# A change to a kernel

A Trainium2 kernel in raw Bass. Each change is traced through the code before it is run; then its result is given, and at the end why.

## The inputs

From the reference program:

~~~python
D_MODEL = 1024
BATCH = 1
SEQ = 1024
DEPTH = 1
N_Q_HEADS = 8
N_KV_HEADS = 2
HEAD_DIM = 64
GQA_GROUP = N_Q_HEADS // N_KV_HEADS
ATTN_WIDTH = N_Q_HEADS * HEAD_DIM
KV_WIDTH = N_KV_HEADS * HEAD_DIM
WINDOW = 128
BLOCK = 128
N_BUCKETS = 32
MAX_DISTANCE = 128
POOL_WINDOWS = (2, 4, 8, 16)
N_POOL_GROUPS = len(POOL_WINDOWS)
POOL_WIDTH = D_MODEL // 2
POOL_GROUP_DIM = POOL_WIDTH // N_POOL_GROUPS
MIX_WIDTH = ATTN_WIDTH + POOL_WIDTH
IN_WIDTH = ATTN_WIDTH + 2 * KV_WIDTH + POOL_WIDTH
D_FF = 2816
MACARON_WEIGHT = 0.5
PLE_DIM = 256
EPS = 1e-6
NEG_INF = -1e30
kernel_name = "hybrid_swa_sink_pool_macaron_ple"
_drawn_inputs = setup_inputs
def setup_inputs(seed: int = 0) -> dict:
    key = jax.random.key(seed)
    ks = jax.random.split(key, 24)
    f32 = jnp.float32
    def nrm(k, shape, scale):
        return jax.random.normal(k, shape, f32) * scale
    def gain(k, shape):
        return 1.0 + 0.05 * jax.random.normal(k, shape, f32)
    L = DEPTH
    return {
        "x": nrm(ks[0], (BATCH, SEQ, D_MODEL), 1.0),
        "p": nrm(ks[1], (DEPTH, BATCH, SEQ, PLE_DIM), 1.0),
        "ffn1_norm": gain(ks[2], (L, D_MODEL)),
        "ffn1_w_gu": nrm(ks[3], (L, D_MODEL, 2 * D_FF), D_MODEL ** -0.5),
        "ffn1_w_down": nrm(ks[4], (L, D_FF, D_MODEL), D_FF ** -0.5),
        "mix_norm": gain(ks[5], (L, D_MODEL)),
        "w_in": nrm(ks[6], (L, D_MODEL, IN_WIDTH), D_MODEL ** -0.5),
        "q_norm": gain(ks[7], (L, HEAD_DIM)),
        "k_norm": gain(ks[8], (L, HEAD_DIM)),
        "rel_bias": nrm(ks[9], (N_BUCKETS, N_Q_HEADS), 0.5),
        "sinks": nrm(ks[10], (L, N_Q_HEADS), 1.0),
        "pool_w": nrm(ks[11], (L, N_POOL_GROUPS, POOL_GROUP_DIM, POOL_GROUP_DIM), POOL_GROUP_DIM ** -0.5),
        "pool_scale": gain(ks[12], (L, POOL_WIDTH)),
        "w_out": nrm(ks[13], (L, MIX_WIDTH, D_MODEL), MIX_WIDTH ** -0.5),
        "ffn2_norm": gain(ks[14], (L, D_MODEL)),
        "ffn2_w_gu": nrm(ks[15], (L, D_MODEL, 2 * D_FF), D_MODEL ** -0.5),
        "ffn2_w_down": nrm(ks[16], (L, D_FF, D_MODEL), D_FF ** -0.5),
        "ple_norm": gain(ks[17], (L, D_MODEL)),
        "ple_w_gate": nrm(ks[18], (L, D_MODEL, D_MODEL), D_MODEL ** -0.5),
        "ple_b_gate": nrm(ks[19], (L, D_MODEL), 0.02),
        "ple_w_proj": nrm(ks[20], (L, PLE_DIM, D_MODEL), PLE_DIM ** -0.5),
        "ple_post_norm": gain(ks[21], (L, D_MODEL)),
    }
def setup_inputs(seed=0):
    import zlib
    import numpy as np
    out = dict(_drawn_inputs(seed))
    spreads = {}
    factors = {'ffn1_norm': 2.8,
     'q_norm': 8.0,
     'k_norm': 8.0,
     'sinks': 178.351,
     'ffn2_norm': 3.611,
     'ple_norm': 25.298,
     'ple_b_gate': 62.304,
     'ple_post_norm': 9.432,
     'rel_bias': 3.211,
     'pool_scale': 4.248}
    for name, (base, spread) in spreads.items():
        noise = np.random.default_rng([zlib.crc32(name.encode()), seed]).standard_normal(out[name].shape)
        drawn = base * np.exp(spread * noise) if base else spread * noise
        out[name] = __import__('jax').numpy.asarray(drawn.astype(out[name].dtype))
    for name, factor in factors.items():
        out[name] = (out[name] * factor).astype(out[name].dtype)
    return out
~~~

## The kernel

This version passes the check below. Parts that the changes do not touch are left out, as marked.

~~~python
import math
from contextlib import ExitStack
import numpy as np
import concourse.bass as bass
from concourse import mybir
F32 = mybir.dt.float32
F32R = mybir.dt.float32r
ACT = mybir.ActivationFunctionType
ALU = mybir.AluOpType
P = 128
D_MODEL = 1024
SEQ = 1024
# ... lines 13 to 25 left out
KT = D_MODEL // P
KH = KT // 2
PT_TILES = PLE_DIM // P
HALF = SEQ // 2
NB = SEQ // P
HB = NB // 2
HPK = N_Q_HEADS // N_KV_HEADS
NG = len(POOL_WINDOWS)
HALO = max(POOL_WINDOWS)
FT = D_FF // P
FH = FT // 2
UNIT = KT * P
SKEW = 3 * P
C_G = {"ffn1": 0, "mix": 8, "ffn2": 16, "ple": 24, "post": 32}
C_BGATE, C_PSCALE, C_QN, C_KN, C_SINK, C_EPS, C_EPSQ = 40, 48, 52, 53, 54, 62, 63
N_SMALL = 64
C_GAIN = [C_G["ffn1"], C_G["mix"], C_G["ffn2"], C_G["ple"]]
K_ID, K_ONES, K_BLK, K_RC = 0, P, 2 * P, 3 * P
N_CONST = K_RC + NG * HALO
W_PROJ, W_IN, N_IN = 0, 2, 10
W_OUT = W_IN + N_IN
W_GATE = W_OUT + KT
# ... lines 48 to 50 left out
SLOTS = 4
LAG = 5
P1, P2, Q6, Q7, Q5, Q4, Q3 = range(7)
# ... lines 54 to 56 left out
QUADS = FT
# ... lines 58 to 67 left out
TR = 10
# ... lines 69 to 91 left out
TOK1_ORDER = [4, 5, 6, 7, 0, 1, 2, 3]
# ... lines 93 to 95 left out
NET = 8
# ... lines 97 to 162 left out
U_QUAD = (3, 4)
GQ = KT // 2
# ... lines 165 to 168 left out
GATE_UNITS = [("p", j) for j in range(GQ)] + [("a", j) for j in range(GQ)] + [("b", j) for j in range(GQ)]
GATE_UNITS += [("c", 0), ("c", 1)]
UNIT_PART = {P1: ("p", 0), P2: ("p", 1), Q6: ("a", 0), Q4: ("a", 1), Q7: ("b", 0), Q5: ("b", 1)}
def gate_part(s, j):
    if s == Q3:
        return GATE_UNITS.index(("c", j // 2)), j % 2
    kind, half = UNIT_PART[s]
    return GATE_UNITS.index((kind, j)), half
# ... lines 177 to 185 stand in the diff
GATE_S_AT = {x: i for i, x in enumerate(GATE_S)}
TOK1_POS = {k: i for i, k in enumerate(TOK1_ORDER)}
# ... lines 188 to 194 stand in the diff
def freed_table():
    kinds = {"e": 0, "act": 0, "lo": 0, "res": RES_FFN}
# ... lines 197 to 217 left out
def program(nc, xT, pT, units, gu, wd, poolw, small, const, onehot, rel, band_row, band, hl, e_dram, actc, wdc, x1, out):
    with ExitStack() as ctx:
# ... lines 220 to 223 left out
        def place(name, shape, at, dt=F32):
            assert base <= at and at + size_of(shape) <= limit, (name, at, limit)
            return nc.alloc_sbuf_tensor_at(name, list(shape), dt, offset=at)
        KB = 1024
        r0 = base
        s_at = r0 + 32 * KB
        r2 = s_at + 112 * KB
        extra_at = r2 + 64 * KB
# ... lines 232 to 241 left out
        x_sb = place("x_sb", (P, KT, SEQ), r0)
# ... lines 243 to 249 left out
        ab, bb, cb = s_at, s_at + 32 * KB, s_at + 64 * KB
        h_hi = [place(f"h_hi{a}", (P, KT, HALF), (ab, bb)[a], F32R) for a in (0, 1)]
        h_lo = [place(f"h_lo{a}", (P, KT, HALF), (ab, bb)[a] + 16 * KB, F32R) for a in (0, 1)]
# ... lines 253 to 276 left out
        hn_at = [cb + 44 * KB + 2 * KB * i for i in (0, 1)]
        hn = [place(f"hn{i}", (P, HALF), hn_at[i]) for i in (0, 1)]
        raw = [place(f"raw{i}", (P, 2 * UNIT), r2 + 8 * KB * i) for i in (0, 1)]
        def t_at(i):
            return r2 + 16 * KB + 4 * KB * i
        def t_slot(n):
            return (n + 2) % TR
        t_f = [place(f"t_f{i}", (P, 4 * P), t_at(i)) for i in range(TR)]
        t_lo = [place(f"t_lo{i}", (P, 4 * P), t_at(i), F32R) for i in range(TR)]
# ... lines 286 to 292 stand in the diff
        dn_lo = [place(f"dn_lo{i}", (P, 2 * HALF), ring_at[i], F32R) for i in range(RING)]
        dn_hi = [place(f"dn_hi{i}", (P, 2 * HALF), ring_at[i] + 4 * KB, F32R) for i in range(RING)]
        dp = [place(f"dp{d}", (P, HALF), t_at(8) + 2 * KB * d) for d in range(KH)]
        acc_at, rstd_at, g0_at = (r3, r3 + 4 * KB), (r3 + 2 * KB, r3 + 6 * KB), (r3 + 8 * KB, extra_at)
# ... lines 297 to 302 stand in the diff
        ub_at = r2 + 16 * KB
        ub = place("ub", (P, NG, UB), ub_at)
# ... lines 305 to 336 left out
        e_root = [place(f"e_root{a}", (P, HALF), bb + 2 * KB * a) for a in (0, 1)]
        hf = [place("h0_f", (P, KT, HALF), r2 + 40 * KB), place("h1_f", (P, KT, HALF), r2)]
        gs_hi = {Q7: place("gq7_hi", (P, KH, HALF), r2 + 16 * KB, F32R), Q6: place("gq6_hi", (P, KH, HALF), r2 + 32 * KB, F32R),
                 Q5: place("gq5_hi", (P, KH, HALF), ab, F32R), Q3: place("gq3_hi", (P, KH, HALF), ab + 8 * KB, F32R)}
        gs_lo = {Q7: place("gq7_lo", (P, KH, HALF), r2 + 24 * KB, F32R), Q6: place("gq6_lo", (P, KH, HALF), r2 + 56 * KB, F32R),
                 Q5: place("gq5_lo", (P, KH, HALF), ab + 16 * KB, F32R), Q3: place("gq3_lo", (P, KH, HALF), ab + 24 * KB, F32R)}
        def gs_source(s, kk):
# ... lines 344 to 357 stand in the diff
        ones = const_sb[:, K_ONES:K_ONES + P]
        blockones = const_sb[:, K_BLK:K_BLK + P]
        NEGM, SM, ES, DEN, RCP, MX = range(6)
        def col(c):
            return small_sb[:, c:c + 1]
        def tok(a):
            return slice(a * HALF, (a + 1) * HALF)
        def plain(ap):
            return ap.bitcast(F32)
# ... lines 367 to 392 left out
        def sem(name):
            return ctx.enter_context(nc.semaphore(name))
# ... lines 395 to 399 left out
        unit_in, unit_hi, unit_lo, unit_out = sem("unit_in"), sem("unit_hi"), sem("unit_lo"), sem("unit_out")
        w_in = [sem(f"w_in{i}") for i in range(SLOTS)]
# ... lines 402 to 406 left out
        rel_one, band_made, band_copied = sem("rel_one"), sem("band_made"), sem("band_copied")
        band_row_out, band_out = sem("band_row_out"), sem("band_out")
# ... lines 409 to 418 stand in the diff
        std_made, rstd_made = sem("std_made"), sem("rstd_made")
        h_normed, h_rounded, h_split = sem("h_normed"), sem("h_rounded"), sem("h_split")
# ... lines 421 to 425 left out
        act_made, act_mixed, act_out = sem("act_made"), sem("act_mixed"), sem("act_out")
# ... lines 427 to 440 left out
        y_made, y_out = sem("y_made"), sem("y_out")
        freed_sem = {"e": e_copied, "act": main_copied, "lo": pool_split, "res": res_added}
        def copied(step):
            kind, value = FREED[MAIN_AT[step]]
            assert kind == "act"
            return value
        def h_count(nrm, k):
            return KT * H_AT[nrm] + (TOK1_POS[k] if nrm == 7 else k) + 1
        def gate_count(s, j):
# ... lines 450 to 466 stand in the diff
            return (KT - 1) * nrm + i
        def gu_count(ph, q, s):
# ... lines 469 to 495 left out
        def dn_count(ph, j, k, d=KH - 1):
# ... lines 497 to 517 left out
        def _(sp):
            def unit_load(n):
# ... lines 520 to 529 left out
                sp.dma_start(plain(w_lo[s][:, :]), hl[mix_unit(n) - W_IN][:, UNIT:2 * UNIT]).then_inc(w_in[s], 16)
            def split_load(u):
                if u:
                    sp.wait_ge(unit_out, 32 * u)
                if u < U_GATE0:
                    sp.dma_start(unit_f[:, :], units[W_IN + u]).then_inc(unit_in, 16)
                    return
                kind, j = GATE_UNITS[u - U_GATE0]
                one, two = slice(0, UNIT // 2), slice(UNIT // 2, UNIT)
                first, second = units[W_GATE + 2 * j], units[W_GATE + 2 * j + 1]
                if kind == "p":
# ... lines 541 to 554 stand in the diff
                sp.dma_start(hl[u][:, UNIT:2 * UNIT], plain(unit_low[:, :])).then_inc(unit_out, 16)
            def mix_unit(n):
                return unit_of(MIXU[n - U_MIX]) if n < U_GATE else W_GATE + n - U_GATE
# ... lines 558 to 591 left out
            def e_piece(n):
# ... lines 593 to 603 left out
                sp.dma_start(e_part[d > 0][:, :], e_dram[a, :, d, :]).then_inc(e_back, 16)
            def e_parts(a):
                sp.wait_ge(e_added, (a + 1) * (KT - 1))
                sp.dma_start(e_dram[a, :, KT, :], e_part[0][:, :]).then_inc(e_parted, 16)
            def ffn(ph, first_units):
                for q in (0, 1):
                    sp.wait_ge(t_split, t_count(ph, 4 * q + 3))
# ... lines 611 to 618 stand in the diff
                    if q % 2 == 0:
                        act_store(ph, q // 2 - 1)
                    n = q - E_QUAD
                    if ph == 0 and n in (KT, 2 * KT):
# ... lines 623 to 629 stand in the diff
                        sp.dma_start(band, band_row.unsqueeze(1).to_broadcast([N_Q_HEADS, P, SKEW])).then_inc(band_out, 16)
                    if q == QUADS - 1:
                        ring_load(ph, 4)
                    if q + 3 < QUADS:
                        sp.wait_ge(t_split, t_count(ph, GU_AT[(q + 1, Q3)]))
                        quad_load(ph, q + 3)
                ring_load(ph, 5)
                for i in range(RING, STEPS):
                    if RING + 1 <= i <= RING + len(LAST):
                        last_store(ph, i - RING - 1)
                    if i == FH + 1:
# ... lines 641 to 643 left out
                        sp.wait_ge(act_made, (ph + 1) * 2 * QUADS)
# ... lines 645 to 647 left out
                    if ph == 0 and E_LOAD <= i < E_LOAD + 2:
# ... lines 649 to 651 left out
                        sp.dma_start(e_root[i - E_LOAD][:, :], e_dram[i - E_LOAD, :, KT, :]).then_inc(e_root_in, 16)
# ... lines 653 to 659 stand in the diff
                        if ph == 0:
                            sp.wait_ge(x_step, ph * XS + 3 * KH)
                            skewed = bass.AP(tensor=band.tensor, offset=P - 1,
# ... lines 663 to 682 stand in the diff
            def pj_load(i):
                s, c = pj_part(i)
                sp.dma_start(pj_raw[s][:, c], units[W_PROJ + s][:, c]).then_inc(pj_in[i], 16)
            for k in range(PT_TILES):
                sp.dma_start(p_raw[:, k, tok(0)], pT[k * P:(k + 1) * P, tok(0)]).then_inc(p_in[k], 16)
# ... lines 688 to 692 left out
            sp.dma_start(p_raw[:, :, tok(1)], pT[:, tok(1)].rearrange("(k p) t -> p k t", p=P)).then_inc(p_in[2], 16)
# ... lines 694 to 710 left out
            ffn(1, list(range(U_GATE, U_GATE + SLOTS)))
            def gate_load(m):
                sp.wait_ge(main_made, len(MAIN) + UNIT_READ[m - SLOTS])
                sp.dma_start(plain(w_hi[m % SLOTS][:, :]), hl[U_GATE0 + m][:, 0:UNIT]).then_inc(w_in[m % SLOTS], 16)
# ... lines 715 to 747 stand in the diff
            steps = [0]
# ... lines 749 to 752 left out
            def pool_input(a, g):
# ... lines 754 to 763 left out
                if a == 0:
                    first, c = slice(HALO, 2 * HALO), K_RC + g * HALO
# ... lines 766 to 795 left out
            for step in PLAN:
                if step[0] == "prep":
                    pool_input(*step[1:])
                elif step[0] == "win" and step[2] in ("k", "q") and QKS_AT[step[1:]] < N_PARTS:
# ... lines 800 to 802 left out
                    pool.tensor_tensor(qs_lo[j % 2][:, :], qb[j % 2][:, :], plain(qs_hi[j % 2][:, :]),
# ... lines 804 to 833 stand in the diff
                pe.matmul(ps, whi, vhi, start=first, stop=False, skip_group_check=onto)
# ... lines 835 to 851 left out
            def norm_sum(nrm):
                pe.wait_ge(squares_added, acc_count(nrm, KT - 1))
                if nrm in (3, 7):
                    pe.wait_ge(res_added, res_base(nrm // 4) + RES_FFN)
                if nrm not in (2, 6, 7):
                    wait_sum_bank(("norm", nrm))
                pe.matmul(norm_bank(nrm)[:, :], ones, acc[nrm % 2][:, :], start=True, stop=True).then_inc(sum_made, 1)
# ... lines 859 to 873 left out
            def wait_first_bank(ph, q, u, a):
# ... lines 875 to 888 left out
                if b == 7:
                    pe.wait_ge(std_made, 4 * ph + 2)
            def first_product(ph, n):
# ... lines 892 to 894 left out
                for k in range(KT):
# ... lines 896 to 898 left out
                    pe.wait_ge(s_split, s_count(ph, "h", a, k))
# ... lines 900 to 905 stand in the diff
                    pe.wait_ge(g0_made, conv_gate_count(ph, 0, q - 2) if q < 4 else g0_count(ph, q - 2))
                elif s == P2:
                    pe.wait_ge(p1_copied, q_count(ph, q))
                elif s == Q6:
                    if q < 4:
                        pe.wait_ge(act_made, conv_act_count(ph, 0, q - 2))
# ... lines 912 to 943 left out
            def down(ph):
                for i in range(STEPS):
# ... lines 946 to 976 left out
                    if i == J[Q7] * FH + 3:
                        norm_sum(4 * ph + 2)
                    if ph == 0 and i == E_SUM:
                        e_sums(0)
                        e_sums(1)
# ... lines 982 to 989 stand in the diff
            pe.wait_ge(warm_set, 1)
# ... lines 991 to 1027 left out
            for step in PLAN:
# ... lines 1029 to 1105 left out
                elif kind == "wout":
                    n, m, a = MAIN_AT[step], MIXU_AT[step], step[1]
                    pe.wait_ge(attn_split, NB * (a + 1))
                    if a and step[2] < 2:
                        terms(main_bank[n % 2], m % SLOTS, a, range(HPK), start=False).then_inc(main_made, 1)
# ... lines 1111 to 1114 left out
                    eight(main_bank[n % 2], m % SLOTS, a).then_inc(main_made, 1)
            ffn(1)
            def gate_operand(s, kk):
                if s in (P1, P2):
# ... lines 1119 to 1125 stand in the diff
                    pe.wait_ge(x_step, xs_q7(1, j))
                elif s == P2:
                    pe.wait_ge(main_copied, gate_copied(j))
                elif s == Q4:
                    pe.wait_ge(std_made, 8)
                elif s == Q6:
# ... lines 1132 to 1158 left out
        def _(act):
            def square(nrm, i, src):
# ... lines 1161 to 1167 left out
                else:
                    act.wait_ge(squares_added, acc_count(nrm, i - 2))
                act.activation(dst[:, :], src, ACT.Square).then_inc(square_made, 1)
            def std(nrm):
                act.wait_ge(sum_made, nrm + 1)
                if nrm in (4, 5):
                    act.wait_ge(h_normed, h_count(nrm - 2, KT - 1))
                elif nrm >= 2:
                    act.wait_ge(s_made, (nrm // 4 + 1) * N_MADE)
                act.activation(rstd[nrm % 2][:, :], norm_bank(nrm)[:, :], ACT.Sqrt, bias=col(C_EPS),
# ... lines 1178 to 1184 stand in the diff
                    act.wait_ge(gu_made, ph * NGU + FIRST)
                elif what == ("h", 1, 0) and ph == 0:
                    for i in range(NET):
                        act.wait_ge(e_moved[i], 16 * (2 * KT // NET))
                act.activation(operand("hi", what), source(what), ACT.Copy).then_inc(s_rounded, 1)
            def round_first(ph, n):
                q, b = n // 4, n % 4
                act.wait_ge(gu_in[q % 2], 16 * (ph * QUADS // 2 + q // 2 + 1))
                act.activation(t_hi[t_slot(n)][:, :], weight_block(q, b), ACT.Copy).then_inc(t_rounded, 1)
# ... lines 1194 to 1364 left out
            for step in PLAN:
# ... lines 1366 to 1408 left out
                elif kind == "scores":
                    u = step[1]
                    off = P if u < 2 else 0
                    for pair in (0, 1):
                        two = slice(2 * pair, 2 * pair + 2)
# ... lines 1414 to 1437 left out
                elif kind == "wout":
# ... lines 1439 to 1441 left out
                    act.dma_start(x1[d * P:(d + 1) * P, tok(a)], x_sb[:, d, tok(a)]).then_inc(x1_out[a], 16)
# ... lines 1443 to 1445 left out
            def gate_copy(j):
                act.wait_ge(main_made, gate_count(P1, j))
                act.activation(gp[j][:, :], gate_bank(P1, j)[:, :], ACT.Copy).then_inc(main_copied, 1)
            def gate_sigmoid(n):
# ... lines 1450 to 1457 stand in the diff
                act.activation(gate_sig(n)[:, :], src, ACT.Sigmoid,
# ... lines 1459 to 1487 stand in the diff
        @block.vector
        def _(dve):
# ... lines 1490 to 1500 left out
            def reciprocal(nrm):
                r = rstd[nrm % 2][:, :]
                dve.wait_ge(std_made, nrm + 1)
                dve.reciprocal(r, r).then_inc(rstd_made, 1)
                dve.wait_ge(rstd_made, nrm + 1)
            def norm_tile(nrm, k):
                if nrm < 6 and h_count(nrm, k) > 2:
                    dve.wait_ge(h_split, h_count(nrm, k) - 2)
                g = C_GAIN[nrm // 2] + k
                dve.scalar_tensor_tensor(hn_of(nrm, k), x_sb[:, k, tok(nrm % 2)], col(g), rstd[nrm % 2][:, :],
# ... lines 1511 to 1518 stand in the diff
                if k:
                    split_tile(nrm, k - 1)
            def make_h(ph, a, k):
                x = x_sb[:, k, tok(a)]
                if ph and k == 0:
                    dve.wait_ge(x1_out[a], 16 * KT)
                dve.scalar_tensor_tensor(x, x, col(C_GAIN[2 * ph] + k), rstd[a][:, :], ALU.mult, ALU.mult).then_inc(s_made, 1)
            def split_s(ph, *what):
                dve.wait_ge(s_rounded, s_count(ph, *what))
                dve.tensor_tensor(operand("lo", what), source(what), plain(operand("hi", what)), ALU.subtract).then_inc(s_split, 1)
# ... lines 1529 to 1533 left out
            def add_t(ph, q, i):
# ... lines 1535 to 1541 left out
                one, two = [(weight_block(q, B11), weight_block(q, B12)), (tile[Q5], weight_block(q, B22)),
# ... lines 1543 to 1654 left out
            def quad(ph, q):
# ... lines 1656 to 1669 left out
                if q > 2:
# ... lines 1671 to 1678 stand in the diff
                    make_c22(ph, q)
# ... lines 1680 to 1684 left out
                    split_t(ph, *x)
# ... lines 1686 to 1691 stand in the diff
                if 0 <= q - U_QUAD[ph] < len(SPLITS[ph]):
                    split_unit(SPLITS[ph][q - U_QUAD[ph]])
# ... lines 1694 to 1698 left out
            def ring_split(ph, i):
                slot = i % RING
                dve.wait_ge(dn_rounded, ph * STEPS + i + 1)
                dve.tensor_tensor(dn_lo[slot][:, :], d_f[slot][:, :], plain(dn_hi[slot][:, :]), ALU.subtract).then_inc(dn_split, 1)
            def half_add(x, term, sign=1.0):
                return dve.scalar_tensor_tensor(x, term, sign * MACARON_WEIGHT, x, ALU.mult, ALU.add)
            def sum_unit(u):
# ... lines 1706 to 1711 stand in the diff
                for i, (to, term) in enumerate(steps_of[GATE_UNITS[u - U_GATE0][0]]):
                    if i:
                        dve.wait_ge(unit_summed, sum(UNIT_SUMS[:u]) + i)
                    dve.tensor_tensor(to, to, term, ALU.add).then_inc(unit_summed, 1)
# ... lines 1716 to 1721 stand in the diff
            def down(ph):
                na, nb, r = 4 * ph + 2, 4 * ph + 3, res_base(ph)
                def out_tile(a, h, d):
                    return x_sb[:, h * KH + d, tok(a)]
                def post_p2(d):
                    dve.wait_ge(dn_made, dn_count(ph, J[P2], FH - 1, d))
                    dve.wait_ge(x_back[0], 16 * KH * (ph + 1))
                    half_add(out_tile(0, 0, d), bank2_of(P2, d)[:, :]).then_inc(res_added, 1)
# ... lines 1730 to 1757 left out
                def post_q4(d):
                    dve.wait_ge(dn_made, dn_count(ph, J[Q4], FH - 1, d))
                    dve.wait_ge(x_step, xs_q7(ph, d))
                    half_add(out_tile(1, 0, d), bank2_of(Q4, d)[:, :]).then_inc(res_added, 1)
# ... lines 1762 to 1767 stand in the diff
                                post_p2(d)
                        elif 5 <= e < 5 + KH - 1:
                            accumulate(na, e - 4)
                    elif j == J[Q5]:
# ... lines 1772 to 1842 left out
                    split_first(0, k + 3)
# ... lines 1844 to 1850 stand in the diff
                    nrm = step[1]
# ... lines 1852 to 1868 left out
                elif kind == "scores":
# ... lines 1870 to 1872 left out
                    for pair in (0, 1):
# ... lines 1874 to 1878 left out
                        two, c = slice(2 * pair, 2 * pair + 2), C_SINK + u % 2 * HPK + 2 * pair
# ... lines 1880 to 1882 left out
                    for pair in (0, 1):
                        two = slice(2 * pair, 2 * pair + 2)
# ... lines 1885 to 1901 left out
                elif kind == "wout":
# ... lines 1903 to 1905 left out
                    dve.wait_ge(main_made, n + 1)
                    x = x_sb[:, d, tok(a)]
                    dve.tensor_tensor(x, x, main_bank[n % 2][:, :], ALU.add).then_inc(res_added, 1)
# ... lines 1909 to 1911 left out
            for i in range(sum(T_EARLY), sum(T_EARLY) + T_GAP):
                split_first(1, T_ITEMS[i])
# ... lines 1914 to 1927 stand in the diff
                    dve.tensor_tensor(gs_lo[s][:, kk, :], gs_source(s, kk), plain(gs_hi[s][:, kk, :]),
                                      ALU.subtract).then_inc(h_split, 1)
            def gate_w2(j):
                dve.wait_ge(main_made, gate_count(Q6, j))
                dve.tensor_tensor(gp[j][:, :], gate_bank(Q6, j)[:, :], gp[j][:, :], ALU.subtract).then_inc(gate_mixed, 1)
            def gate_w3(j):
                dve.wait_ge(main_made, gate_count(Q7, j))
                dve.wait_ge(gate_mixed, mixed_count("w2", j))
                dve.tensor_tensor(gw[j][:, :], gate_bank(Q7, j)[:, :], gp[j][:, :], ALU.add).then_inc(gate_mixed, 1)
# ... lines 1937 to 1944 stand in the diff
                dve.tensor_tensor(gw[j][:, :], gate_bank(Q5, j)[:, :], gw[j][:, :], ALU.add).then_inc(gate_mixed, 1)
            def gate_c12(j):
                dve.wait_ge(main_made, gate_count(Q3, j))
                dve.tensor_tensor(gp[j][:, :], gate_bank(Q3, j)[:, :], gp[j][:, :], ALU.add).then_inc(gate_mixed, 1)
            reciprocal(7)
            for i, k in enumerate(TOK1_ORDER):
# ... lines 1951 to 1981 stand in the diff
                    gated_out(GQ + j - 1)
                gate_c21(j)
            for j in range(GQ):
                gate_c22(j)
                gated_out(2 * GQ + j - 1)
            for j in range(GQ):
# ... lines 1988 to 1990 left out
def build(nc, xT, pT, units, gu, wd, poolw, small, const, onehot, rel, out):
# ... lines 1992 to 1994 left out
    e_dram = nc.dram_tensor("e_dram", (2, P, KT + 1, HALF), F32, kind="Internal").ap()
# ... lines 1996 to 2027 left out
def kernel(x, p, ffn1_norm, ffn1_w_gu, ffn1_w_down, mix_norm, w_in, q_norm, k_norm,
# ... lines 2029 to 2040 left out
    units = np.concatenate([proj, pack_square(w_in), pack_square(w_out), pack_square(np.asarray(ple_w_gate)[0])])
# ... lines 2042 to 2065 left out
~~~

## The check

Each version is built for the chip and then run in the instruction-level simulator with its race detector on. The run must end, and the outputs must be finite and agree with the reference within bounds. A version can fail by a data race, a semaphore race, a deadlock, NaN or inf, wrong values, a read of memory that it has not written, or a refusal by the build. The simulator fills memory that was never written with NaN and refuses most reads of bytes that still belong to an earlier tile.

## Change 1, to the kernel above

~~~diff
--- before.py
+++ after.py
@@ -177,9 +177,10 @@
 UNIT_READ = [max(n for n, x in enumerate(GATE_SEQ) if gate_part(*x)[0] == m) + 1 for m in range(len(GATE_UNITS))]
 GATE_OUT = [(0, 2 * j) for j in range(GQ)] + [(1, 2 * j) for j in range(GQ)]
 GATE_OUT += [(1, 2 * j + 1) for j in range(GQ)] + [(0, 2 * j + 1) for j in range(GQ)]
-E_RING = 6
-POOL_OUTS = 3 * GQ
-GATE_S = [(s, kk) for s in (Q6, Q7, Q5, Q3) for kk in range(KH)]
+E_FIRST = 28
+E_SCALE = [30, 31, 32] + list(range(46, 55)) + list(range(59, 63))
+assert len(E_SCALE) == 2 * KT
+GATE_S = [(s, kk) for s in (Q6, Q5, Q7, Q3) for kk in range(KH)]
 MIX_SEQ = [("w2", j) for j in range(GQ)] + [(x, j) for j in range(GQ) for x in ("w3", "c21")]
 MIX_SEQ += [(x, j) for x in ("c22", "c12") for j in range(GQ)]
 MIX_AT = {x: i for i, x in enumerate(MIX_SEQ)}
@@ -188,7 +189,7 @@
 U_GATE0 = N_IN + KT
 N_SPLIT = U_GATE0 + len(GATE_UNITS)
 SPLITS = [list(range(U_GATE0)), list(range(U_GATE0, N_SPLIT))]
-UNIT_LOADS = [1 if u < U_GATE0 else {"p": 1, "a": 2, "b": 3, "c": 2}[GATE_UNITS[u - U_GATE0][0]] for u in range(N_SPLIT)]
+UNIT_LOADS = [1 if u < U_GATE0 else {"p": 1, "a": 1, "b": 2, "c": 2}[GATE_UNITS[u - U_GATE0][0]] for u in range(N_SPLIT)]
 UNIT_SUMS = [0 if u < U_GATE0 else {"p": 0, "a": 3, "b": 2, "c": 0}[GATE_UNITS[u - U_GATE0][0]] for u in range(N_SPLIT)]
 def unit_of(step):
     return dram_unit(step[2], step[3]) if step[0] == "win" else W_OUT + step[2]
@@ -286,7 +287,6 @@
         t_hi = [place(f"t_hi{i}", (P, 4 * P), t_at(i) + 2 * KB, F32R) for i in range(TR)]
         unit_f = place("unit_f", (P, UNIT), t_at(TR + 1))
         unit_rounded = place("unit_rounded", (P, UNIT), t_at(TR), F32R)
-        unit_g = place("unit_g", (P, UNIT), t_at(TR))
         unit_low = place("unit_low", (P, UNIT), t_at(TR + 1), F32R)
         ring_at = [r2, r2 + 8 * KB, t_at(10), t_at(0), t_at(2), t_at(4)]
         d_f = [place(f"d_f{i}", (P, 2 * HALF), ring_at[i]) for i in range(RING)]
@@ -297,6 +297,7 @@
         acc = [place(f"acc{a}", (P, HALF), acc_at[a]) for a in (0, 1)]
         rstd = [place(f"rstd{a}", (P, HALF), rstd_at[a]) for a in (0, 1)]
         p1 = [place("p1_0", (P, HALF), acc_at[0]), place("p1_1", (P, HALF), rstd_at[0])]
+        unit_g = place("unit_g", (P, UNIT), acc_at[1])
         g0 = [place(f"g0_{i}", (P, HALF), g0_at[i]) for i in (0, 1)]
         UB = HALO + HALF
         q_sb = place("q_sb", (P, HPK, SEQ), r2)
@@ -344,14 +345,20 @@
             return {Q7: hf[0][:, kk, :], Q6: hf[1][:, KH + kk, :], Q5: hf[1][:, kk, :], Q3: hf[0][:, KH + kk, :]}[s]
         gp = [place(f"gp{j}", (P, HALF), cb + 32 * KB + 2 * KB * j) for j in range(GQ)]
         gw = [place(f"gw{j}", (P, HALF), r2 + 40 * KB + 2 * KB * j) for j in range(GQ)]
-        e_at = [hn_at[0], hn_at[1], rstd_at[0], cb + 40 * KB, acc_at[1], rstd_at[1]]
-        eg = [place(f"eg{i}", (P, HALF), e_at[i]) for i in range(E_RING)]
-        re_sb = [place("re0", (P, HALF), extra_at), place("re1", (P, HALF), cb + 42 * KB)]
-        sig = [place("sig0", (P, HALF), g0_at[0]), place("sig1", (P, HALF), acc_at[0])]
+        h1g_hi = place("h1g_hi", (P, KH, HALF), r2 + 16 * KB, F32R)
+        h1g_lo = place("h1g_lo", (P, KH, HALF), r2 + 24 * KB, F32R)
+        eg = place("eg", (P, 2 * KT, HALF), bb)
+        re_sb = [place(f"re{a}", (P, HALF), hn_at[a]) for a in (0, 1)]
+        sig_at = [g0_at[0], acc_at[0], hn_at[0], hn_at[1]]
+        sig = [place(f"sig{i}", (P, HALF), sig_at[i]) for i in range(GQ)]
         def gate_bank(s, j):
             return bank[j if s == Q4 else KH + j]
         def gate_sig(n):
-            return sig[n % 2] if n < 2 * GQ else (gw if n < 3 * GQ else gp)[n % GQ]
+            return sig[n % GQ] if n < 2 * GQ else (gw if n < 3 * GQ else gp)[n % GQ]
+        def rounded_of(nrm, k):
+            return h1g_hi[:, k - KH, :] if nrm == 7 else h_hi[nrm % 2][:, k, :]
+        def low_of(nrm, k):
+            return h1g_lo[:, k - KH, :] if nrm == 7 else h_lo[nrm % 2][:, k, :]
         def hn_of(nrm, k):
             return hf[nrm - 6][:, k, :] if nrm >= 6 else hn[k % 2][:, :]
         ident = const_sb[:, K_ID:K_ID + P]
@@ -409,10 +416,9 @@
         bias_in = sem("bias_in")
         e_copied = sem("e_copied")
         e_moved = [sem(f"e_moved{i}") for i in range(NET)]
-        re_moved = [sem(f"re_moved{a}") for a in (0, 1)]
+        re_out = [sem(f"re_out{a}") for a in (0, 1)]
         gate_gated, gate_mixed, e_scaled = sem("gate_gated"), sem("gate_mixed"), sem("e_scaled")
-        gq76_made, gq53_made = sem("gq76_made"), sem("gq53_made")
-        y_pool, unit_summed = sem("y_pool"), sem("unit_summed")
+        gs_made, extra_in, unit_summed = sem("gs_made"), sem("extra_in"), sem("unit_summed")
         re_in = [sem(f"re_in{a}") for a in (0, 1)]
         main_made, main_copied, sig_made = sem("main_made"), sem("main_copied"), sem("sig_made")
         square_made, squares_added, sum_made = sem("square_made"), sem("squares_added"), sem("sum_made")
@@ -450,17 +456,14 @@
             return len(MAIN) + GATE_AT[(s, j)] + 1
         def gate_copied(j):
             return sum(kind == "act" for kind, _ in FREED) + j + 1
+        def gs_made_count(s, kk):
+            return KH * (Q7, Q5, Q6, Q3).index(s) + kk + 1
         def gs_count(s, kk):
             return h_count(7, TOK1_ORDER[KH - 1]) + GATE_S_AT[(s, kk)] + 1
         def mixed_count(what, j):
             return MIX_AT[(what, j)] + 1
         def unit_loaded(u):
             return 16 * sum(UNIT_LOADS[:u + 1])
-        def wait_out(engine, n):
-            if n < POOL_OUTS:
-                engine.wait_ge(y_pool, n + 1)
-            else:
-                engine.wait_ge(y_made, n - POOL_OUTS + 1)
         def sq_count(nrm, i):
             return KT * nrm + i + 1
         def acc_count(nrm, i):
@@ -541,14 +544,23 @@
                     sp.dma_start(unit_f[:, :], first).then_inc(unit_in, 16)
                 elif kind == "a":
                     sp.dma_start(unit_f[:, :], first).then_inc(unit_in, 16)
-                    sp.dma_start(unit_g[:, :], second).then_inc(unit_in, 16)
                 elif kind == "b":
                     sp.dma_start(unit_f[:, one], second[:, one]).then_inc(unit_in, 16)
                     sp.dma_start(unit_f[:, two], first[:, one]).then_inc(unit_in, 16)
-                    sp.dma_start(unit_g[:, one], second[:, two]).then_inc(unit_in, 16)
                 else:
                     for i, part in enumerate((one, two)):
                         sp.dma_start(unit_f[:, part], units[W_GATE + 4 * j + 2 * i + 1][:, two]).then_inc(unit_in, 16)
+            def split_extra(u):
+                if not UNIT_SUMS[u]:
+                    return
+                kind, j = GATE_UNITS[u - U_GATE0]
+                second = units[W_GATE + 2 * j + 1]
+                if sum(UNIT_SUMS[:u]):
+                    sp.wait_ge(unit_summed, sum(UNIT_SUMS[:u]))
+                if kind == "a":
+                    sp.dma_start(unit_g[:, :], second).then_inc(extra_in, 16)
+                else:
+                    sp.dma_start(unit_g[:, 0:UNIT // 2], second[:, UNIT // 2:UNIT]).then_inc(extra_in, 16)
             def split_store(u):
                 sp.wait_ge(unit_lo, u + 1)
                 sp.dma_start(hl[u][:, 0:UNIT], plain(unit_rounded[:, :])).then_inc(unit_out, 16)
@@ -611,8 +623,12 @@
                     quad_load(ph, q + 2)
                 for q in range(1, QUADS):
                     u = q - U_QUAD[ph]
+                    if 0 <= u < len(SPLITS[ph]):
+                        split_extra(SPLITS[ph][u])
                     if 0 < u <= len(SPLITS[ph]):
                         split_store(SPLITS[ph][u - 1])
+                    if ph and 0 <= u < len(SPLITS[ph]):
+                        split_load(SPLITS[ph][u])
                     if q == QUADS - 1:
                         for i in range(4):
                             ring_load(ph, i)
@@ -623,7 +639,7 @@
                         e_parts(n // KT - 1)
                     if ph == 0 and 0 <= n < 2 * KT:
                         e_piece(n)
-                    if 0 <= u < len(SPLITS[ph]):
+                    if ph == 0 and 0 <= u < len(SPLITS[ph]):
                         split_load(SPLITS[ph][u])
                     if ph == 0 and q == BAND_QUAD:
                         sp.wait_ge(band_row_out, 16)
@@ -653,7 +669,7 @@
                     if ph == 0 and i == E_STORE:
                         sp.wait_ge(e_rstd, 2)
                         for a in (0, 1):
-                            sp.dma_start(e_dram[a, :, KT, :], e_root[a][:, :]).then_inc(re_moved[a], 16)
+                            sp.dma_start(e_dram[a, :, KT, :], e_root[a][:, :]).then_inc(re_out[a], 16)
                     if i >= FH + 4 and (i - FH - 4) % 4 == 0 and first_units:
                         unit_load(first_units.pop(0))
                     if i == 4 * FH:
@@ -663,20 +679,16 @@
                                              ap=[[SKEW - 1, P], [P * SKEW, N_Q_HEADS], [1, 2 * P]])
                             sp.wait_ge(band_out, 16)
                             sp.dma_start(bias[:, :, :], skewed).then_inc(bias_in, 16)
-                        else:
-                            for j in range(NET):
-                                sp.wait_ge(e_moved[j], 16 * (2 * KT // NET))
-                            for a in (0, 1):
-                                sp.wait_ge(re_moved[a], 16)
-                            sp.wait_ge(act_made, 4 * QUADS)
-                            sp.dma_start(re_sb[0][:, :], e_dram[0, :, KT, :]).then_inc(re_in[0], 16)
-                    if ph == 1 and 4 * FH < i <= 4 * FH + 2:
-                        e_load(i - 4 * FH - 1)
-            def e_load(n):
-                a, d = GATE_OUT[n]
-                if n >= E_RING:
-                    wait_out(sp, n - E_RING)
-                sp.dma_start(eg[n % E_RING][:, :], e_dram[a, :, d, :]).then_inc(e_moved[n % E_RING], 16)
+                    if ph == 1 and i == E_FIRST - 1:
+                        for j in range(NET):
+                            sp.wait_ge(e_moved[j], 16 * (2 * KT // NET))
+                        for a in (0, 1):
+                            sp.wait_ge(re_out[a], 16)
+                            sp.dma_start(re_sb[a][:, :], e_dram[a, :, KT, :]).then_inc(re_in[a], 16)
+                    if ph == 1 and E_FIRST <= i < E_FIRST + 2 * KT:
+                        n = i - E_FIRST
+                        a, d = GATE_OUT[n]
+                        sp.dma_start(eg[:, n, :], e_dram[a, :, d, :]).then_inc(e_moved[n % NET], 16)
             def x_load(k, rows, a, i):
                 sp.dma_start(x_sb[:, k:k + rows, tok(a)],
                              xT[k * P:(k + rows) * P, tok(a)].rearrange("(k p) t -> p k t", p=P)).then_inc(x_in[i], 16)
@@ -715,33 +727,20 @@
                 sp.dma_start(plain(w_lo[m % SLOTS][:, :]), hl[U_GATE0 + m][:, UNIT:2 * UNIT]).then_inc(w_in[m % SLOTS], 16)
             def store(n):
                 a, d = GATE_OUT[n]
-                wait_out(sp, n)
+                sp.wait_ge(y_made, n + 1)
                 sp.dma_start(out[d * P:(d + 1) * P, tok(a)], x_sb[:, d, tok(a)]).then_inc(y_out, 16)
-            sp.wait_ge(h_normed, h_count(6, KT - 1))
-            e_load(2)
-            sp.wait_ge(squares_added, acc_count(7, KT - 1))
-            e_load(3)
-            sp.dma_start(re_sb[1][:, :], e_dram[1, :, KT, :]).then_inc(re_in[1], 16)
-            sp.wait_ge(std_made, 8)
-            e_load(4)
-            for m in range(SLOTS, 2 * SLOTS - 1):
+            for m in range(SLOTS, 2 * SLOTS):
                 gate_load(m)
-            sp.wait_ge(h_normed, h_count(7, TOK1_ORDER[-1]))
-            e_load(5)
-            gate_load(2 * SLOTS - 1)
+            for n in (0, 1):
+                store(n)
             for n in range(SLOTS):
+                gate_load(2 * SLOTS + n)
+                if n >= 2:
+                    store(n)
+            for n in range(SLOTS, 4 * GQ):
+                if 2 * GQ <= n < 2 * GQ + 2:
+                    gate_load(3 * SLOTS + n - 2 * GQ)
                 store(n)
-                e_load(n + E_RING)
-                gate_load(2 * SLOTS + n)
-            for n in range(SLOTS, 2 * GQ):
-                store(n)
-                e_load(n + E_RING)
-                if n % 2:
-                    gate_load(3 * SLOTS + (n - SLOTS) // 2)
-            for n in range(2 * GQ, 4 * GQ):
-                store(n)
-                if n + E_RING < 4 * GQ:
-                    e_load(n + E_RING)
             sp.wait_ge(y_out, 16 * 4 * GQ)
         @block.gpsimd
         def _(pool):
@@ -804,30 +803,6 @@
                                        ALU.subtract).then_inc(qk_split, 1)
             pool.wait_ge(pool_in, 2 * NG)
             down_weights(1)
-            def scale_e(n):
-                a = GATE_OUT[n][0]
-                pool.wait_ge(re_in[a], 16)
-                pool.wait_ge(e_moved[n % E_RING], 16 * (2 * KT // NET + n // E_RING + 1))
-                e = eg[n % E_RING][:, :]
-                pool.tensor_tensor(e, e, re_sb[a][:, :], ALU.mult).then_inc(e_scaled, 1)
-            for n in range(GQ):
-                scale_e(n)
-            for kk in range(KH):
-                pool.wait_ge(gq76_made, kk + 1)
-                pool.wait_ge(h_split, h_count(7, KH + kk))
-                q = hf[1][:, kk, :]
-                pool.tensor_tensor(q, q, hf[1][:, KH + kk, :], ALU.subtract).then_inc(gq53_made, 1)
-            for kk in range(KH):
-                pool.wait_ge(gq76_made, KH + kk + 1)
-                q = hf[0][:, KH + kk, :]
-                pool.tensor_tensor(q, q, hf[1][:, KH + kk, :], ALU.subtract).then_inc(gq53_made, 1)
-            for n in range(POOL_OUTS):
-                a, d = GATE_OUT[n]
-                x = x_sb[:, d, tok(a)]
-                pool.wait_ge(gate_gated, n + 1)
-                pool.tensor_tensor(x, x, eg[n % E_RING][:, :], ALU.add).then_inc(y_pool, 1)
-                if n + GQ < 4 * GQ:
-                    scale_e(n + GQ)
         @block.tensor
         def _(pe):
             def three(ps, whi, wlo, vhi, vlo, first, last, onto=False):
@@ -900,6 +875,8 @@
                     c, i = slice(k % KH * P, (k % KH + 1) * P), t_slot(at)
                     last = three(ps[:, :], t_hi[i][:, c], t_lo[i][:, c], operand("hi", ("h", a, k)),
                                  operand("lo", ("h", a, k)), k == 0, k == KT - 1)
+                    if (ph, n, k) == (0, 2, 1):
+                        norm_sum(1)
                 last.then_inc(gu_made, 1)
             def wait_bank(ph, q, s):
                 if s == P1:
@@ -982,8 +959,8 @@
             def ffn(ph):
                 for n in range(FIRST):
                     first_product(ph, n)
-                    if n == 1 - ph:
-                        norm_sum(4 * ph + 1)
+                    if ph and n == 0:
+                        norm_sum(5)
                 for q, s in GU_SEQ:
                     product(ph, q, s)
                 down(ph)
@@ -1119,7 +1096,7 @@
                     k = kk + KH * (s == P2)
                     return h_hi[0][:, k, :], h_lo[0][:, k, :]
                 if s == Q4:
-                    return h_hi[1][:, KH + kk, :], h_lo[1][:, KH + kk, :]
+                    return h1g_hi[:, kk, :], h1g_lo[:, kk, :]
                 return gs_hi[s][:, kk, :], gs_lo[s][:, kk, :]
             def wait_gate_bank(s, j):
                 if s == P1:
@@ -1178,7 +1155,7 @@
                                scale=1.0 / D_MODEL).then_inc(std_made, 1)
             def round_h(nrm, k):
                 act.wait_ge(h_normed, h_count(nrm, k))
-                act.activation(h_hi[nrm % 2][:, k, :], hn_of(nrm, k), ACT.Copy).then_inc(h_rounded, 1)
+                act.activation(rounded_of(nrm, k), hn_of(nrm, k), ACT.Copy).then_inc(h_rounded, 1)
             def round_s(ph, *what):
                 act.wait_ge(s_made, made(ph, *what))
                 if what[:2] == ("s", Q3):
@@ -1450,8 +1427,6 @@
                 if n < GQ:
                     act.wait_ge(main_made, gate_count(P2, n))
                     src = gate_bank(P2, n)[:, :]
-                    if n >= 2:
-                        act.wait_ge(gate_gated, n - 1)
                 else:
                     act.wait_ge(gate_mixed, mixed_count(("c21", "c22", "c12")[n // GQ - 1], n % GQ))
                     src = gate_sig(n)[:, :]
@@ -1459,29 +1434,26 @@
                                bias=col(C_BGATE + GATE_OUT[n][1])).then_inc(sig_made, 1)
             def gate_round(s):
                 for kk in range(KH):
-                    if s == Q6:
-                        act.wait_ge(gq76_made, KH + kk + 1)
+                    act.wait_ge(gs_made, gs_made_count(s, kk))
+                    if s == Q5:
+                        act.wait_ge(main_made, gate_count(P2, GQ - 1))
                     elif s == Q7:
-                        act.wait_ge(gq76_made, kk + 1)
-                    elif s == Q5:
-                        act.wait_ge(gq53_made, kk + 1)
-                        act.wait_ge(main_made, gate_count(P2, GQ - 1))
-                    else:
-                        act.wait_ge(gq53_made, KH + kk + 1)
+                        act.wait_ge(main_made, gate_count(Q4, GQ - 1))
                     act.activation(gs_hi[s][:, kk, :], gs_source(s, kk), ACT.Copy).then_inc(h_rounded, 1)
             for j in range(GQ - 1):
                 gate_copy(j)
             std(7)
+            for i, k in enumerate(TOK1_ORDER[:KH]):
+                round_h(7, k)
+                if i == 1:
+                    gate_copy(GQ - 1)
             gate_sigmoid(0)
-            gate_copy(GQ - 1)
-            for k in TOK1_ORDER[:KH]:
-                round_h(7, k)
             gate_sigmoid(1)
             gate_round(Q6)
+            gate_round(Q5)
             gate_sigmoid(2)
+            gate_sigmoid(3)
             gate_round(Q7)
-            gate_sigmoid(3)
-            gate_round(Q5)
             gate_round(Q3)
             for n in range(GQ, 4 * GQ):
                 gate_sigmoid(n)
@@ -1511,8 +1483,7 @@
                                          ALU.mult, ALU.mult).then_inc(h_normed, 1)
             def split_tile(nrm, k):
                 dve.wait_ge(h_rounded, h_count(nrm, k))
-                a = nrm % 2
-                dve.tensor_tensor(h_lo[a][:, k, :], hn_of(nrm, k), plain(h_hi[a][:, k, :]), ALU.subtract).then_inc(h_split, 1)
+                dve.tensor_tensor(low_of(nrm, k), hn_of(nrm, k), plain(rounded_of(nrm, k)), ALU.subtract).then_inc(h_split, 1)
             def tile(nrm, k):
                 if k < KT:
                     norm_tile(nrm, k)
@@ -1671,8 +1642,6 @@
                     if more:
                         split_t(ph, *todo[0])
                     make_w3(ph, q)
-                if 0 <= q - U_QUAD[ph] < len(SPLITS[ph]):
-                    sum_unit(SPLITS[ph][q - U_QUAD[ph]])
                 for x in todo[1:3]:
                     split_t(ph, *x)
                 if q > 2:
@@ -1686,6 +1655,8 @@
                 if not more:
                     for i in range(EARLY):
                         ring_split(ph, i)
+                if 0 <= q - U_QUAD[ph] < len(SPLITS[ph]):
+                    sum_unit(SPLITS[ph][q - U_QUAD[ph]])
                 make_c21(ph, q)
                 if ph == 0 and 0 <= q - E_QUAD < 2 * KT:
                     e_accumulate(q - E_QUAD)
@@ -1706,6 +1677,7 @@
                 if not UNIT_SUMS[u]:
                     return
                 dve.wait_ge(unit_in, unit_loaded(u))
+                dve.wait_ge(extra_in, 16 * sum(n > 0 for n in UNIT_SUMS[:u + 1]))
                 one, two = slice(0, UNIT // 2), slice(UNIT // 2, UNIT)
                 f0, f1, g0_, g1_ = unit_f[:, one], unit_f[:, two], unit_g[:, one], unit_g[:, two]
                 steps_of = {"a": [(f0, g0_), (f0, g1_), (f1, f0)], "b": [(f1, f0), (f0, g0_)]}
@@ -1716,6 +1688,12 @@
             def split_unit(u):
                 dve.wait_ge(unit_hi, u + 1)
                 dve.tensor_tensor(unit_low[:, :], unit_f[:, :], plain(unit_rounded[:, :]), ALU.subtract).then_inc(unit_lo, 1)
+            def scale_e(n):
+                a, d = GATE_OUT[n]
+                dve.wait_ge(re_in[a], 16)
+                dve.wait_ge(e_moved[n % NET], 16 * (2 * KT // NET + n // NET + 1))
+                e = eg[:, n, :]
+                dve.scalar_tensor_tensor(e, e, col(C_G["post"] + d), re_sb[a][:, :], ALU.mult, ALU.mult).then_inc(e_scaled, 1)
             def split_poolw():
                 dve.wait_ge(poolw_hi, 1)
                 dve.tensor_tensor(pw_lo[:, :], raw_m[:, :], plain(pw_hi[:, :]), ALU.subtract).then_inc(poolw_split, 1)
@@ -1762,6 +1740,8 @@
                 for i in range(EARLY, STEPS):
                     ring_split(ph, i)
                     j, e = i // FH, i % FH
+                    if ph and i in E_SCALE:
+                        scale_e(E_SCALE.index(i))
                     if j == J[Q6]:
                         if e == 2:
                             for d in range(KH):
@@ -1844,7 +1824,7 @@
             ffn(0)
             dve.wait_ge(bias_in, 16)
             for a in (0, 1):
-                dve.wait_ge(re_moved[a], 16)
+                dve.wait_ge(re_out[a], 16)
             for step in PLAN:
                 kind = step[0]
                 if kind == "norm":
@@ -1914,14 +1894,12 @@
             ffn(1)
             def gated_out(n):
                 a, d = GATE_OUT[n]
-                e, x = eg[n % E_RING][:, :], x_sb[:, d, tok(a)]
+                e, x = eg[:, n, :], x_sb[:, d, tok(a)]
                 dve.wait_ge(sig_made, n + 1)
                 dve.wait_ge(e_scaled, n + 1)
-                dve.scalar_tensor_tensor(e, gate_sig(n)[:, :], col(C_G["post"] + d), e, ALU.mult,
-                                         ALU.mult).then_inc(gate_gated, 1)
-                if n >= POOL_OUTS:
-                    dve.wait_ge(gate_gated, n + 1)
-                    dve.tensor_tensor(x, x, e, ALU.add).then_inc(y_made, 1)
+                dve.tensor_tensor(e, e, gate_sig(n)[:, :], ALU.mult).then_inc(gate_gated, 1)
+                dve.wait_ge(gate_gated, n + 1)
+                dve.tensor_tensor(x, x, e, ALU.add).then_inc(y_made, 1)
             def gate_split(s, kks):
                 for kk in kks:
                     dve.wait_ge(h_rounded, gs_count(s, kk))
@@ -1937,8 +1915,7 @@
             def gate_c21(j):
                 n = GQ + j
                 dve.wait_ge(gate_mixed, mixed_count("w3", j))
-                if n >= 2:
-                    dve.wait_ge(gate_gated, n - 1)
+                dve.wait_ge(gate_gated, n - GQ + 1)
                 dve.tensor_tensor(gate_sig(n)[:, :], gate_bank(Q4, j)[:, :], gw[j][:, :], ALU.subtract).then_inc(gate_mixed, 1)
             def gate_c22(j):
                 dve.wait_ge(main_made, gate_count(Q5, j))
@@ -1951,31 +1928,37 @@
                 norm_tile(7, k)
                 if 1 <= i <= KH:
                     split_tile(7, TOK1_ORDER[i - 1])
+            def gate_sum(s, kk):
+                to, one, two, first = {Q7: (hf[0][:, kk, :], hf[1][:, kk, :], hf[0][:, kk, :], None),
+                                       Q5: (hf[1][:, kk, :], hf[1][:, kk, :], hf[1][:, KH + kk, :], None),
+                                       Q6: (hf[1][:, KH + kk, :], hf[1][:, KH + kk, :], hf[0][:, kk, :], Q7),
+                                       Q3: (hf[0][:, KH + kk, :], hf[0][:, KH + kk, :], hf[1][:, KH + kk, :], Q6)}[s]
+                if first is None:
+                    dve.wait_ge(h_normed, h_count(7, kk))
+                else:
+                    dve.wait_ge(gs_made, gs_made_count(first, kk))
+                dve.tensor_tensor(to, one, two, ALU.subtract).then_inc(gs_made, 1)
+            for s in (Q7, Q5):
+                for kk in range(KH):
+                    gate_sum(s, kk)
             for kk in range(KH):
-                q = hf[0][:, kk, :]
-                dve.wait_ge(h_normed, h_count(7, kk))
-                dve.tensor_tensor(q, hf[1][:, kk, :], q, ALU.subtract).then_inc(gq76_made, 1)
-            gated_out(0)
-            for kk in range(KH):
-                q = hf[1][:, KH + kk, :]
-                dve.wait_ge(gq53_made, kk + 1)
-                dve.wait_ge(gq76_made, kk + 1)
-                dve.tensor_tensor(q, q, hf[0][:, kk, :], ALU.subtract).then_inc(gq76_made, 1)
+                gate_sum(Q6, kk)
                 if kk:
                     gate_split(Q6, [kk - 1])
             gate_split(Q6, [KH - 1])
+            gated_out(0)
+            gate_split(Q5, range(KH))
             gated_out(1)
+            for kk in range(KH):
+                gate_sum(Q3, kk)
+            gate_w2(0)
             gate_split(Q7, range(KH))
+            gate_w2(1)
             gated_out(2)
-            gate_w2(0)
-            gate_split(Q5, (0, 1))
+            gate_w2(2)
             gated_out(3)
-            gate_w2(1)
-            gate_split(Q5, (2, 3))
-            gate_w2(2)
-            gate_split(Q3, (0, 1))
             gate_w2(3)
-            gate_split(Q3, (2, 3))
+            gate_split(Q3, range(KH))
             for j in range(GQ):
                 gate_w3(j)
                 if j:
~~~

### Trace

1. Hunks in order.
 - Constants: `E_RING`, `POOL_OUTS` go; `E_FIRST = 28` and a 16-entry `E_SCALE` come; `GATE_S` becomes Q6, Q5, Q7, Q3.
 - `UNIT_LOADS`: a 2→1, b 3→2.
 - `unit_g` moves from `t_at(TR)` to `acc_at[1]`.
 - `eg` becomes 16 resident tiles at `bb`; `re_sb` moves to `hn_at`; `sig` has four slots; `h1g_hi/lo` appear at r2+16/24 KB.
 - Semaphores: `re_out`, `gs_made`, `extra_in` replace `re_moved`, `gq76_made`, `gq53_made`, `y_pool`.
 - SP: `split_extra`, an earlier phase-1 `split_load`, e loads inside the down loop on `e_moved[n % NET]`, a new store/gate_load order.
 - Pool: scaling, subtractions and adds removed.
 - PE: `norm_sum(1)` moves inside first product 2; Q4 reads `h1g`.
 - ACT: reordered rounds and sigmoids.
 - DVE: `sum_unit` later, `scale_e`, `gate_sum`, both output operations.

2. `unit_g`. UNIT is 1024 words, 4 KiB, so it covers r3+4 KB to r3+8 KB: `acc[1]` and `rstd[1]`. Only units a and b use it: SPLITS[1] indices 4 to 11, quads 8 to 15 of phase 1. Is `rstd[1]` still live? Its reader is `make_h(1, 1, k)` before those quads, and SP has passed `t_split` waits for quad 8. `p1` uses `acc_at[0]` and `rstd_at[0]`. The next accumulation for norm 7 is in `down`. Closed.

3. `extra_in`. `split_extra(u)` waits `unit_summed >= sum(UNIT_SUMS[:u])`, and the sum before it waited for the previous full `extra_in`. First a unit: wait 16; second: issued after 3 sums, wait 32; first b: after 12 sums, wait 80. One DMA is in flight at a time. `unit_in` for b waits both its DMAs. Closed. The later `sum_unit` could block if ACT rounds the unit before the `t` rounds that DVE now needs first; those ACT lines are left out.

4. `norm_sum(1)` after `(ph, n, k) == (0, 2, 1)`. It sits between matmuls of an open group; a matmul in another bank leaves that group's bits alone. Would n=2 need token half 1, or a block split after `reciprocal(1)`? The lines that map n to `a` and bank, and the DVE prelude, are left out. No finding.

5. `gate_sum`. Q7 writes hf[0][kk] from hf[1][kk]; Q5 then overwrites hf[1][kk] on the same engine; Q6 waits `gs_made` of Q7 (kk+1), Q3 waits that of Q6 (8+kk+1). The counts follow emission Q7, Q5, Q6, Q3. Does Q6 overwrite hf[1][KH+kk] while ACT still rounds it? `split_tile(7, TOK1_ORDER[i - 1])` for i=1..4 waited `h_rounded` for k=4..7. Closed.

6. `h1g` shares r2+16..32 KB with `gq7_hi/lo`. ACT's Q7 round waits `main_made` for the last Q4, so Q4's reads are over. The low half is written on DVE after that round. Down-ring slots 3 and 4 lie there too, but norm 7 follows the last residual add through `norm_sum(7)`. Q5 and Q3 go over `h_hi[0]/h_lo[0]` after the last P2. Closed, given that GATE_SEQ, left out, runs all Q4 before Q7; the a units precede the b units in the slot ring.

7. `sig[2]`, `sig[3]` alias `re_sb`. The last `re_sb` read is `scale_e(15)` at i=62; ACT's sigmoid 2 follows `gate_round(Q5)`, which waits a `gs_made` that DVE raises after `down`. `gate_c21(j)` writes `sig[j]` after `gate_gated >= j+1`, and DVE itself read it. Closed.

8. Gate tail for deadlock. SP loads units 4..7, then stores 0 and 1: `gated_out(1)` needs the Q5 round, hence P2 done, hence units 0..3 only. `store(2)` follows loads 8 to 10; `gated_out(2)` needs the Q7 round, hence Q4 and units 4..7. `store(3)` follows load 11. Progress holds.

9. `eg` at bb to bb+32 KB, from SP step 28. Its 16 × 2 KiB cover `h_hi[1]` and `h_lo[1]`, which norm 7 no longer writes. What down keeps in bb before step 28 is left out. `scale_e` uses SBUF operands with a per-partition column on DVE, which is legal.

10. The e loads' semaphores. SP: `if ph == 1 and E_FIRST <= i < E_FIRST + 2 * KT:` issues n = i−28 with `.then_inc(e_moved[n % NET], 16)`, NET = 8. So e_moved[3] takes n=3 at i=31 and n=11 at i=39. Phase 0 left it at 32, confirmed by SP's wait at i=27. DVE: `dve.wait_ge(e_moved[n % NET], 16 * (2 * KT // NET + n // NET + 1))`; for n=3 this is 16·(2+0+1) = 48, for n=11 it is 64.

11. Is n=11 issued only after n=3 has been seen to land? The printed path from i=31 to i=39 holds no `e_moved` wait. The DVE wait for n=3 is at E_SCALE[3] = 46, and SP at 39 depends on down-ring progress, not on that wait. The ring has six slots, so SP at i=39 need only know about steps near 33. Thus, unless those steps show that n=3 has landed, both DMAs can be in flight, and 48 = 32 + 16 can be reached by parts of n=3 and parts of n=11.

12. Could queue order save it? Both come from SP. The Trainium skill's DMA page says that completion is not FIFO per issuing engine, and that with two DMAs in flight on one semaphore a wait for the first's count can pass before the first has landed; it asks for one semaphore per in-flight slot. The old code met this: `e_load` reused `e_moved[n % E_RING]` only after `wait_out`. The same question stands for n=4 (i=32, wait at 47) and n=12 (i=40), and up to n=7 with n=15 (wait at 50, second issue at 43). For n=0, wait at i=30 and n=8 at 36, the ordering is looser still to settle.

13. Weighing. The buffer aliases and gate tail close on printed waits. The fault forecast is in phase 1's down: the wait for 48 on e_moved[3], if it can be met by increments of two unordered loads. In every schedule SP issues n=11 well before DVE's step 46. Whether the detector treats loads of one queue as ordered is the main doubt; otherwise the unseen ACT, GATE_SEQ and bb lines are the remaining risks. A semaphore race is forecast.

Verdict before the run: it fails with a semaphore race (chance of passing: 42 in 100).

### Result

The version passed the check. It also gave the right result on a Trainium2 chip.

## Why change 1 passed

A near version failed with a semaphore race:

~~~text
SemaphoreRace: SP (I-954) increments semaphore 119:unit_in from 352 to 368 and is not ordered after Activation (I-12758)'s wait for it >= 352, which can be met by SP (I-951) (incremented it to 352) and also by this update: on hardware the wait may pass after either.
~~~

From that version to this one:

~~~diff
--- before.py
+++ after.py
@@ -190,5 +190,5 @@
 N_SPLIT = U_GATE0 + len(GATE_UNITS)
 SPLITS = [list(range(U_GATE0)), list(range(U_GATE0, N_SPLIT))]
-UNIT_LOADS = [1 if u < U_GATE0 else {"p": 1, "a": 2, "b": 3, "c": 2}[GATE_UNITS[u - U_GATE0][0]] for u in range(N_SPLIT)]
+UNIT_LOADS = [1 if u < U_GATE0 else {"p": 1, "a": 1, "b": 2, "c": 2}[GATE_UNITS[u - U_GATE0][0]] for u in range(N_SPLIT)]
 UNIT_SUMS = [0 if u < U_GATE0 else {"p": 0, "a": 3, "b": 2, "c": 0}[GATE_UNITS[u - U_GATE0][0]] for u in range(N_SPLIT)]
 def unit_of(step):
@@ -419,5 +419,5 @@
         re_out = [sem(f"re_out{a}") for a in (0, 1)]
         gate_gated, gate_mixed, e_scaled = sem("gate_gated"), sem("gate_mixed"), sem("e_scaled")
-        gs_made, unit_summed = sem("gs_made"), sem("unit_summed")
+        gs_made, extra_in, unit_summed = sem("gs_made"), sem("extra_in"), sem("unit_summed")
         re_in = [sem(f"re_in{a}") for a in (0, 1)]
         main_made, main_copied, sig_made = sem("main_made"), sem("main_copied"), sem("sig_made")
@@ -559,7 +559,7 @@
                     sp.wait_ge(unit_summed, sum(UNIT_SUMS[:u]))
                 if kind == "a":
-                    sp.dma_start(unit_g[:, :], second).then_inc(unit_in, 16)
+                    sp.dma_start(unit_g[:, :], second).then_inc(extra_in, 16)
                 else:
-                    sp.dma_start(unit_g[:, 0:UNIT // 2], second[:, UNIT // 2:UNIT]).then_inc(unit_in, 16)
+                    sp.dma_start(unit_g[:, 0:UNIT // 2], second[:, UNIT // 2:UNIT]).then_inc(extra_in, 16)
             def split_store(u):
                 sp.wait_ge(unit_lo, u + 1)
@@ -1678,4 +1678,5 @@
                     return
                 dve.wait_ge(unit_in, unit_loaded(u))
+                dve.wait_ge(extra_in, 16 * sum(n > 0 for n in UNIT_SUMS[:u + 1]))
                 one, two = slice(0, UNIT // 2), slice(UNIT // 2, UNIT)
                 f0, f1, g0_, g1_ = unit_f[:, one], unit_f[:, two], unit_g[:, one], unit_g[:, two]
~~~

The likeliest break was the separate load of `unit_g`. SP now runs `split_extra(SPLITS[ph][u])` before `split_store(SPLITS[ph][u - 1])`, and only that store waits for `unit_lo`, which follows the rounding of the previous unit.

The near version counted that load on `unit_in`. There, 352 = 16 · 22: 18 units before `U_GATE0` and four "p" units, one load each. Activation's wait for 352 matches `unit_loaded` of the last "p" unit, though the line that waits is left out. The update from 352 to 368 is the 23rd load, the next unit's `unit_g`, since `split_extra` comes before `split_load`. `split_extra` does not hold it back: `sum(UNIT_SUMS[:u])` is 0 there, so it makes no wait.

The deciding rule comes from the message: once an increment has brought a semaphore to the value waited for, a further increment that could also meet that wait must be ordered after the wait or after the increments that the wait counted; here it is ordered after neither.

Now the load uses `.then_inc(extra_in, 16)`, "a" counts 1 and "b" 2 on `unit_in`, and DVE waits separately for `extra_in`. The next `unit_in` increment comes from `split_load`, after `unit_lo`. Successive `extra_in` loads are separated by `unit_summed`.

The trace in hindsight. Step 13 went wrong in forecasting a report from an overlap that steps 10 to 12 had not shown. Their counts are right: `e_moved[3]` takes n=3 at SP step 31 and n=11 at 39, and DVE's step 46 waits for 48. Step 13 took that overlap as given. It did not check whether SP, which at 39 knows that down step 33 is done and so that its ring load, issued after n=3, has landed, then knows that n=3 has landed too.

`ring_split(ph, i)` precedes `scale_e` in step 46 and needs step 46's ring load, which SP issues after step 39. By the DMA page an increment lands only after every earlier write from its SDMA engine, and these loads of 128 partitions use all 16, so n=11 had landed before the wait, as n=3 had before SP issued n=11. That the checker credits this order is an inference. For n=0 to 2 (waits at 30 to 32, second loads at 36 to 38) the printed lines do not show the order.

The DMA page's warning about two DMAs on one semaphore still stands for the chip; one correct chip run does not remove it. Step 3 closed `extra_in` without asking why it is separate from `unit_in`.

To carry over. When a load is moved ahead of the store that waited for the previous item's reader, check whether its semaphore is one that reader still waits on, and if so, order the load after the increments that the wait counts or give it its own semaphore. For two loads sharing a semaphore, find whether the later increment is ordered after the wait or after the increments that the wait counted, before forecasting a report.
